# A change to a kernel

A Trainium2 kernel in raw Bass. Each change is traced through the code before it is run; then its result is given, and at the end why.

## The inputs

From the reference program:

~~~python
D_MODEL = 1024
BATCH = 1
SEQ = 512
DEPTH = 2
CHUNK = 64
Q_BLOCK = 128
N_BUCKETS = 32
MAX_DISTANCE = 128
EPS = 1e-6
A_HEADS = D_MODEL // 256
A_QK_DIM = 64
A_V_DIM = 2 * A_QK_DIM
A_WIDTH = A_HEADS * A_V_DIM
CONV_CH = D_MODEL // 2
CONV_WIDTH = 31
EVEN_IN = 3 * A_WIDTH + 2 * CONV_CH
GLA_HEADS = 4
GLA_KEY = D_MODEL // 2
GLA_VAL = D_MODEL
GLA_DK = GLA_KEY // GLA_HEADS
GLA_DV = GLA_VAL // GLA_HEADS
GATE_RANK = 16
GATE_TAU = 16.0
ODD_IN = 2 * GLA_KEY + 2 * GLA_VAL + GATE_RANK
PEER_HEADS = 8
N_KEYS = 128
N_EXPERTS = N_KEYS * N_KEYS
PEER_TOPK = 16
PEER_KEY_DIM = 256
PEER_HALF = PEER_KEY_DIM // 2
TOKEN_BLOCK = 128
kernel_name = "hybrid_diffattn_conformer_gla_peer"
_drawn_inputs = setup_inputs
def setup_inputs(seed: int = 0) -> dict:
    key = jax.random.key(seed)
    ks = iter(jax.random.split(key, 32))
    f32 = jnp.float32
    n_even = (DEPTH + 1) // 2
    n_odd = DEPTH // 2
    def nrm(shape, scale):
        return jax.random.normal(next(ks), shape, f32) * scale
    def gain(shape):
        return 1.0 + nrm(shape, 0.02)
    return {
        "x": nrm((BATCH, SEQ, D_MODEL), 1.0),
        "rel_bias": nrm((N_BUCKETS, A_HEADS), 0.1),
        "ln_mix": gain((DEPTH, D_MODEL)),
        "ln_ffn": gain((DEPTH, D_MODEL)),
        "even_w_in": nrm((n_even, D_MODEL, EVEN_IN), D_MODEL ** -0.5),
        "lam_q1": nrm((n_even, A_QK_DIM), 0.1),
        "lam_k1": nrm((n_even, A_QK_DIM), 0.1),
        "lam_q2": nrm((n_even, A_QK_DIM), 0.1),
        "lam_k2": nrm((n_even, A_QK_DIM), 0.1),
        "subln_g": gain((n_even, A_V_DIM)),
        "conv_w": nrm((n_even, CONV_WIDTH, CONV_CH), CONV_WIDTH ** -0.5),
        "conv_b": nrm((n_even, CONV_CH), 0.02),
        "conv_ln_g": gain((n_even, CONV_CH)),
        "conv_ln_b": nrm((n_even, CONV_CH), 0.02),
        "even_w_out": nrm((n_even, A_WIDTH + CONV_CH, D_MODEL), (A_WIDTH + CONV_CH) ** -0.5),
        "odd_w_in": nrm((n_odd, D_MODEL, ODD_IN), D_MODEL ** -0.5),
        "w_gate2": nrm((n_odd, GATE_RANK, GLA_KEY), GATE_RANK ** -0.5),
        "b_gate2": nrm((n_odd, GLA_KEY), 0.1),
        "gla_norm_g": gain((n_odd, GLA_DV)),
        "odd_w_out": nrm((n_odd, GLA_VAL, D_MODEL), GLA_VAL ** -0.5),
        "peer_w_query": nrm((DEPTH, D_MODEL, PEER_HEADS * PEER_KEY_DIM), D_MODEL ** -0.5),
        "peer_sub_keys": nrm((DEPTH, PEER_HEADS, 2, N_KEYS, PEER_HALF), PEER_HALF ** -0.5),
        "peer_u": nrm((DEPTH, N_EXPERTS, D_MODEL), D_MODEL ** -0.5),
        "peer_v": nrm((DEPTH, N_EXPERTS, D_MODEL), 0.25),
        "ln_final": gain((D_MODEL,)),
    }
def setup_inputs(seed=0):
    import zlib
    import numpy as np
    out = dict(_drawn_inputs(seed))
    spreads = {}
    factors = {'lam_q1': 63.302,
     'conv_ln_g': 2.825,
     'conv_ln_b': 3.035,
     'gla_norm_g': 14.551,
     'ln_final': 8.117,
     'ln_ffn': 3.034,
     'subln_g': 2.951}
    for name, (base, spread) in spreads.items():
        noise = np.random.default_rng([zlib.crc32(name.encode()), seed]).standard_normal(out[name].shape)
        drawn = base * np.exp(spread * noise) if base else spread * noise
        out[name] = __import__('jax').numpy.asarray(drawn.astype(out[name].dtype))
    for name, factor in factors.items():
        out[name] = (out[name] * factor).astype(out[name].dtype)
    return out
~~~

## The kernel

This version passes the check below. Parts that the changes do not touch are left out, as marked.

~~~python
import math
from contextlib import ExitStack
import numpy as np
import concourse.bass as bass
from concourse import mybir
F32 = mybir.dt.float32
BF16 = mybir.dt.bfloat16
U32 = mybir.dt.uint32
ALU = mybir.AluOpType
ACT = mybir.ActivationFunctionType
AX = mybir.AxisListType.X
P = 128
D = 1024
T = 512
KD = D // P
TT = T // P
# ... lines 17 to 31 left out
PH = 8
TOPK = 16
NK = 128
REL = 640
TPG = 4
NG = NK // TPG
STREAM = 2 * NK
RING = 8
CHK = 32
GT = 1
TD = T - GT * P
DT = TT - GT
NCK = TD // CHK
BT = 8
NB = TD // BT
# ... lines 47 to 55 stand in the diff
C_CONVB = C_CONVW + CT * TAPS
C_LNG = C_CONVB + CT
# ... lines 58 to 61 left out
K_ID = 0
# ... lines 63 to 70 left out
A_XS = 16384
A_PICK = 20480
A_X = A_PICK + 3 * TT * P
A_GR = A_X + 4096 + 3072 + 256
A_SMALL = A_GR + 2 * TPG * TD
A_RING = A_SMALL + 2176
ARENA = A_RING + NBUF * D
def build(nc, x_d, cols_d, const_d, hot_d, relb_d, wmix_d, wz_d, wg2_d, wq_d, u_d, ur0_d, ur1_d, v0_d, v1_d,
          gffn_d, lnf_d, out_d):
    gate_d = nc.dram_tensor("gate_scratch", [NG, P, NST, TPG * CHK], F32).ap()
    h_d = nc.dram_tensor("h_scratch", [NG, P, TPG * TD], F32).ap()
    ur_d, v_d = (ur0_d, ur1_d), (v0_d, v1_d)
    vr_d = [v.rearrange("n g (q d) -> (n g q) d", q=TPG) for v in v_d]
    skew_d = nc.dram_tensor("skew_scratch", [HEADS, P, REL], F32).ap()
    with ExitStack() as ctx:
        def sb(name, shape, dt=F32):
            return ctx.enter_context(nc.sbuf_tensor(name, shape, dt))
        def sem(name):
            return ctx.enter_context(nc.semaphore(name))
        x = sb("x_res", [P, TT, D])
        xnT = sb("xnT", [P, KD, T])
        xnh = sb("xnh", [P, KD, TD], BF16)
        xnl = sb("xnl", [P, KD, TD], BF16)
# ... lines 94 to 117 left out
        arena = sb("arena", [P, ARENA])
        ps = ctx.enter_context(nc.psum_tensor("ps", [P, 8, 512], F32))
        def view(at, *shape):
            n = int(np.prod(shape))
            v = arena[:, at:at + n]
            if len(shape) == 1:
                return v
            names = "abcde"[:len(shape)]
            return v.rearrange(f"p ({' '.join(names)}) -> p {' '.join(names)}", **dict(zip(names[1:], shape[1:])))
# ... lines 127 to 131 left out
        ident = const[:, K_ID:K_ID + P]
# ... lines 133 to 139 left out
        xs = view(A_XS, TT, D)
        xg = xs[:, 0]
        hst = [view(A_XS + D + TPG * TD * s, TPG, TD) for s in range(2)]
        hsf = [view(A_XS + D + TPG * TD * s, TPG * TD) for s in range(2)]
        picks = view(A_PICK, 3, TT, P)
        pk = viewb(A_GR + TPG * TD, 4, TD)
        ring = [view(A_RING + D * s, D) for s in range(NBUF)]
# ... lines 147 to 186 left out
        gbc = view(o + 4096, D)
        eq = viewb(o + 3072, TT * TOPK, TOPK, 2)
        mul = viewb(o + 4096, TT * TOPK, TOPK, 2)
        half = viewb(o + 3072, TT * TOPK, TOPK // 2, 2)
        quarter = viewb(o + 3072 + 512, TT * TOPK, TOPK // 4, 2)
        eighth = viewb(o + 3072 + 768, TT * TOPK, TOPK // 8, 2)
        assert o + 5120 <= A_GR
        o = A_SMALL
        val = view(o, TT, 2, TOPK)
        idx = view(o + 128, TT, 2, TOPK)
        cval = view(o + 256, TT, TOPK)
        cidx = view(o + 320, TT, TOPK)
        rank = [view(o + 384 + 64 * s, TT * TOPK) for s in range(2)]
        ranks = view(o + 384, 2 * TT * TOPK)
        idx_2 = viewb(o + 512, 2, TT, TOPK, 2)
        rank_2 = viewb(o + 640, TT * TOPK, 2)
        ex = view(o + 512, TT * PH, TOPK)
        esm = view(o + 1024, TT * PH)
        erc = view(o + 1056, TT * PH)
        gt = view(o + 1088, TT, P)
        pos = [view(o + 1600 + 64 * s, TT * TOPK) for s in range(3)]
        eidx = view(o + 1792, P).bitcast(U32)
        hg = view(o + 1920, P)
        cf = view(o + 2048, P)
        assert o + 2176 <= A_RING
        gst = [xnT[:].rearrange("p k t -> p (k t)").rearrange("p (g q) -> p g q", g=NG), view(A_X, NG, TPG * CHK)]
        oh = viewb(A_X + 4096, 3, 2, BT * P)
# ... lines 214 to 224 stand in the diff
        rest_in = sem("rest_in")
        zeros_ready = sem("zeros_ready")
# ... lines 227 to 240 left out
        xs_ready = sem("xs_ready")
# ... lines 242 to 286 left out
        tile_used = sem("tile_used")
        gelu_done = sem("gelu_done")
# ... lines 289 to 310 left out
        gat_in = [sem(f"gat_in{s}") for s in range(NBUF)]
        gat_free = sem("gat_free")
        hg_ready = sem("hg_ready")
# ... lines 314 to 330 left out
        after = [1, 0]
        @block.sync
        def _(sp):
# ... lines 334 to 356 left out
            def peer_loads(L):
                T0, G0 = STREAM * L, 2 * NG * L
                def head_load(h):
                    sp.wait_ge(s_done, h + (PH * L + 1))
# ... lines 361 to 367 left out
                for q in range(TPG):
                    sp.dma_start(raw[0][:, q], u_d[L, 0][:, q * D:(q + 1) * D]).then_inc(first_in[q], 16)
                sp.dma_start(rawf[1], u_d[L, 1]).then_inc(raw_in[1], 16)
                sp.dma_start(gbc, gffn_d[L]).then_inc(gbc_in, 16)
# ... lines 372 to 375 left out
                with sp.Fori(0, PH - 1) as h:
# ... lines 377 to 379 left out
                with sp.Fori(PH - 1, 2 * PH - 1) as h:
                    for s in range(2):
                        stream_load(u_d[L, h * 2 + (2 + s)], h * 2 + (2 + s), s)
                def gates_load(g, s):
# ... lines 384 to 389 stand in the diff
                gates_load(NG - 1, 1)
                stream_load(v_d[L][:, NG - 1], NG + 1, 1)
                for s in range(2):
                    sp.wait_ge(h_out[s], 16 * ((NG // 2 - 1) * (L + 1) + 1))
                with sp.Fori(0, NG // 2 - 1) as i:
# ... lines 395 to 404 left out
            skewed = bass.AP(skew_d.tensor, P - 1, [[REL - 1, P], [P * REL, HEADS], [1, T]])
# ... lines 406 to 413 left out
            sp.wait_ge(tile_used, STREAM + RING)
# ... lines 415 to 422 left out
            for tt in range(TT):
                sp.wait_ge(xs_ready, 4 * TT + tt + 1)
                sp.dma_start(out_d[tt * P:(tt + 1) * P], f_y[:, tt]).then_inc(y_out, 16)
            sp.wait_ge(y_out, 16 * TT)
# ... lines 427 to 447 stand in the diff
            act.sem_inc(gelu_done, 2)
            for s in range(2):
                act.dma_start(prime[s:s + 1], const_d[s:s + 1, 0:P]).then_inc(h_out[s], 16)
                act.dma_start(prime[2 + s:3 + s], const_d[s:s + 1, 0:P]).then_inc(g_out[s], 16)
            def norm_tile(k, tt):
# ... lines 453 to 456 left out
                act.activation((m_xs if k == 0 else xs)[:, tt], x[:, tt], ACT.Square, accum_out=ss[:, tt:tt + 1])
                act.drain()
                act.activation(std[:, tt:tt + 1], ss[:, tt:tt + 1], ACT.Sqrt, bias=epsc[:], scale=1.0 / D).then_inc(norm_std, 1)
# ... lines 460 to 560 left out
            def mixer1():
# ... lines 562 to 568 left out
                act.activation(g_z, ps[:, j % 2], ACT.Identity, bias=ident[:, RANK:RANK + 1]).then_inc(p_free, 1)
# ... lines 570 to 625 left out
            def arrival(L, n):
                return 16 * (16 * 2 * L + n // RING + 1 - (L + 1) * (n % RING == 0))
# ... lines 628 to 632 left out
            def peer(L):
                T0, G0 = STREAM * L, 2 * NG * L
                def ahead(n):
                    if n < TPG:
                        act.wait_ge(first_in[n], 16 * (L + 1))
                    split_hi(T0 + n, n % RING, arrival(L, n) if n >= TPG and n % TPG == 0 else None)
# ... lines 639 to 645 left out
                def tile(n, between=None):
                    c = n // TPG
# ... lines 648 to 659 stand in the diff
                    act.activation(qT.rearrange("p a b -> p (a b)"), ps[:, 2:4].rearrange("p a b -> p (a b)"),
                                   ACT.Copy).then_inc(q_out, 1)
                def scores_out(h):
                    act.wait_ge(s_done, h + (PH * L + 2))
                    act.wait_ge(topk_done, h + (PH * L + 1))
                    act.activation(sc.rearrange("p a s n -> p (a s n)"), ps[:, 4:6].rearrange("p a b -> p (a b)"),
                                   ACT.Copy).then_inc(s_out, 1)
                def gates_out(b):
                    c, at = b // 4, 2 + 2 * (b % 2)
                    act.wait_ge(g_built, NB * L + b + 3)
                    if b % 4 == 0:
                        act.wait_ge(g_out[c % 2], 16 * (NST // 2 * L + c // 2 + 1))
                    act.activation(gst[c % 2].rearrange("p g (q t) -> p (g q) t", q=TPG)[:, :, (b % 4) * BT:(b % 4 + 1) * BT],
                                   ps[:, at:at + 2].rearrange("p a (t n) -> p n (a t)", t=4),
                                   ACT.Copy).then_inc(g_read, 1)
                    if b % 4 == 3 and c < NST:
                        act.wait_ge(g_read, NB * L + b + 3)
                        act.dma_start(gate_d[:, :, c].rearrange("g p q -> p g q"), gst[c % 2]).then_inc(g_out[c % 2], 16)
                def high(k):
                    s = k % 2
                    act.wait_ge(cf_ready, NG * L + k + 1)
                    act.wait_ge(tile_used, T0 + NK + TPG * (k + 1))
                    act.activation(chi[s].rearrange("p a b -> p (a b)"), hst[s].rearrange("p a b -> p (a b)"),
                                   ACT.Copy).then_inc(chi_ready, 1)
                for n in range(NK):
                    if n < RING:
                        tile(n, {0: queries_out, 1: scores_out}.get(n))
                    else:
                        tile(n, {1: queries_out, 2: scores_out}.get(n % RING) if n < NK // 2 else None)
                    if B0 <= n < B0 + NB:
                        gates_out(n - B0)
                    if n >= TPG and n % TPG == 1 and n // TPG - 1 < NG - 2:
                        h_store(n // TPG - 1)
                    if n == NK // 2 + 4:
                        act.wait_ge(ge_sub, L + 1)
                        act.activation(ex, ex, ACT.Exp).then_inc(ge_exp, 1)
                    if n == NK // 2 + 7:
                        act.wait_ge(pick_tr, 3 * L + 1)
# ... lines 698 to 703 stand in the diff
                    if k:
                        high(k)
                    if k + 1 < NG:
                        for q in range(AHEAD - TPG if k == 0 else 0, TPG):
                            ahead(NK + TPG * (k + 1) + q)
                    if k == HG_GROUP:
                        act.wait_ge(hg_ready, L + 1)
                        act.activation(hg, hg, ACT.Gelu_apprx_tanh).then_inc(hg_act, 1)
# ... lines 712 to 718 left out
        def _(dve):
# ... lines 720 to 723 left out
            def norm_tile(k, tt):
# ... lines 725 to 727 left out
                dve.tensor_scalar((m_xs if k == 0 else xs)[:, tt], x[:, tt], rstd[:, tt:tt + 1], None, ALU.mult).then_inc(xs_ready, 1)
# ... lines 729 to 735 left out
            def norm_split(k, tt):
                norm_high(k, tt)
                if tt >= GT:
# ... lines 739 to 743 left out
                    dve.tensor_tensor(xnl[:, :, at], src, xnh[:, :, at], ALU.subtract).then_inc(xn_split, 1)
            outs = [0]
            def project_out(m):
                for step, (tt, dh) in enumerate(out_steps[m]):
# ... lines 748 to 751 left out
                    dve.tensor_tensor(xp, xp, ps[:, j % 2], ALU.add).then_inc(o_free, 1)
# ... lines 753 to 757 left out
            def mixer0():
# ... lines 759 to 765 left out
                dve.tensor_scalar(relb8[:], relb[:].unsqueeze(2).to_broadcast([32, HEADS, 32]), QK ** 0.5, None, ALU.mult).then_inc(prep, 1)
# ... lines 767 to 803 left out
                def logits(u):
# ... lines 805 to 807 left out
                    for s in range(2):
                        dve.tensor_tensor_reduce(m_e[u % 3][:, s, 0:n], ps[:, 2 + 2 * (u % 2) + s, 0:n], m_bias[:, h, T - n:T],
                                                 -(QK ** -0.5), 3e38, ALU.add, ALU.min, nmax[:, u, s:s + 1]).then_inc(l_read, 1)
                    dve.drain().then_inc(nm_ready, 1)
                def combine(u):
# ... lines 813 to 819 left out
                    dve.scalar_tensor_tensor(e1, e2, ratio[:, u:u + 1], e1, ALU.mult, ALU.add).then_inc(p_ready, 1)
                def values_out(u):
                    dve.wait_ge(ao_done, u + 1)
                    dve.tensor_scalar(m_ao[:, u // HEADS, (u % HEADS) * DV:(u % HEADS + 1) * DV], ps[:, 7, 0:DV],
                                      einv[:, u, 0:1], None, ALU.mult).then_inc(ao_out, 1)
                def scale_heads(tt):
                    for h in range(HEADS):
                        u = HEADS * tt + h
                        a = m_ao[:, tt, h * DV:(h + 1) * DV]
                        dve.tensor_scalar(a, a, hrstd[:, u:u + 1], None, ALU.mult).then_inc(heads_ready, 1)
# ... lines 830 to 834 left out
                dve.tensor_tensor(m_sig[:, 0], m_sig[:, 0], m_sig[:, 1], ALU.add).then_inc(conv_done, 1)
                for u in range(16):
                    combine(u)
                    if u == 0:
                        dve.wait_ge(st_done, 1)
                        for ct in range(CT):
                            dve.scalar_tensor_tensor(m_y[:, ct], ps[:, 7], -1.0 / (CT * P), m_y[:, ct],
                                                     ALU.mult, ALU.add).then_inc(yc_ready, 1)
# ... lines 843 to 846 left out
                    if u == 1:
# ... lines 848 to 851 left out
                        dve.tensor_tensor(m_sig[:, 2], m_sig[:, 2], m_sig[:, 3], ALU.add).then_inc(sq_sum, 1)
# ... lines 853 to 858 left out
                    if u == 5:
                        for ct in range(CT):
                            dve.tensor_tensor(m_y[:, ct], m_y[:, ct], m_rs, ALU.mult).then_inc(cn_ready, 1)
# ... lines 862 to 874 left out
            def mixer1():
                dve.wait_ge(lg_abs, 1)
                dve.tensor_tensor(g_nla, g_rl, g_ab, ALU.add).then_inc(nla_ready, 1)
                for tt in range(TT):
                    dve.wait_ge(p_free, U0 + 1 + TT + HEADS + TT + 1 + tt + 1)
                    dve.tensor_tensor(g_k[:, tt], g_k[:, tt], g_dec[:, tt], ALU.mult).then_inc(kdec_ready, 1)
                def states(n):
                    hp, i = n // TT, n % TT
                    dve.wait_ge(kv_done, n + 1)
                    for c in (2 * i, 2 * i + 1):
                        for h in (2 * hp, 2 * hp + 1):
# ... lines 886 to 888 left out
                            else:
                                dve.wait_ge(st_ready, 4 * n + h % 2 + (1 if c % 2 else -1))
                                dve.scalar_tensor_tensor(g_st[:, c, h], g_st[:, c - 1, h], dcy[:, h, c:c + 1], kv,
                                                         ALU.mult, ALU.add).then_inc(st_ready, 1)
                def gated_heads(tt):
                    dve.wait_ge(go_ss, HEADS * (tt + 1))
                    dve.wait_ge(p_free, U0 + 1 + TT + HEADS + TT + 1 + TT + 2 * TT + TT + tt + 1)
                    for b in range(2):
                        g = g_g[:, tt, b * 512:(b + 1) * 512]
                        dve.tensor_tensor(g, g, ps[:, 4 + 2 * (tt % 2) + b], ALU.mult).then_inc(go_out, 1)
                def scale_heads(tt):
# ... lines 900 to 904 left out
                    for h in range(HEADS):
                        g = g_g[:, tt, h * DVG:(h + 1) * DVG]
                        dve.tensor_scalar(g, g, hrstd[:, tt * HEADS + h:tt * HEADS + h + 1], None,
                                          ALU.mult).then_inc(heads_ready, 1)
# ... lines 909 to 929 left out
            def arrival(L, n):
                return 16 * (16 * 2 * L + n // RING + 1 - (L + 1) * (n % RING == 0))
            def split_lo(n, s, first):
# ... lines 933 to 935 left out
                dve.tensor_tensor(lo[:, s], raw[s // TPG][:, s % TPG], hi[:, s], ALU.subtract).then_inc(lo_ready, 1)
            def peer(L):
                T0, G0 = STREAM * L, 2 * NG * L
                def ahead(n):
                    if n < TPG:
                        dve.wait_ge(first_in[n], 16 * (L + 1))
                    split_lo(T0 + n, n % RING, arrival(L, n) if n >= TPG and n % TPG == 0 else None)
                norm_split(2 * L + 1, TT - 1)
                for n in range(AHEAD):
                    ahead(n)
# ... lines 946 to 969 stand in the diff
                    pairs = [(tt, s) for tt in range(TT) for s in range(2)]
# ... lines 971 to 977 stand in the diff
                        dve.max(val[:, tt, s, 0:8], sc[:, tt, s])
                    dve.drain()
                    for tt, s in pairs:
                        dve.max_index(idx[:, tt, s, 0:8].bitcast(U32), val[:, tt, s, 0:8], sc[:, tt, s])
                        dve.match_replace(sc2[:, tt, s], val[:, tt, s, 0:8], sc[:, tt, s], -3e38)
                    dots(1 if h else 0)
                    dve.drain()
                    for tt, s in pairs:
                        dve.max(val[:, tt, s, 8:16], sc2[:, tt, s])
                    dve.drain()
# ... lines 988 to 994 stand in the diff
                    dve.memset(cand[:, :, 64:80], -3e38)
                    for first, rows, width in ((0, 4, TOPK), (4, TOPK - 4, 4)):
# ... lines 997 to 999 left out
                        dve.tensor_tensor(cand[:, :, at:at + rows * width].rearrange("p t (a b) -> p t a b", a=rows),
                                          a, b, ALU.add)
                    dve.drain()
# ... lines 1003 to 1009 stand in the diff
                        dve.match_replace(cand2[:, tt], cval[:, tt, 0:8], cand[:, tt], -3e38)
                    dve.drain()
# ... lines 1012 to 1018 stand in the diff
                    dve.tensor_copy(picks[:, 2, :, h * TOPK:(h + 1) * TOPK], cval)
                    dve.drain()
                    ci = cidx.rearrange("p a k -> p (a k)").bitcast(U32)
                    side, shift, low = [p.bitcast(U32) for p in pos]
                    dve.tensor_scalar(side, ci, 6, None, ALU.logical_shift_right)
                    dve.drain()
                    dve.tensor_scalar(shift, side, -2.0, 4.0, ALU.mult, ALU.add)
                    dve.tensor_scalar(low, side, -12.0, 15.0, ALU.mult, ALU.add)
                    dve.drain()
# ... lines 1028 to 1034 stand in the diff
                    dve.tensor_copy(rank_2.rearrange("p a c -> p (a c)"), ranks.bitcast(U32))
                    dve.drain()
                    dve.tensor_tensor(eq, iota_2[:, 0:TOPK].unsqueeze(1).to_broadcast([P, TT * TOPK, TOPK, 2]),
                                      rank_2.unsqueeze(2).to_broadcast([P, TT * TOPK, TOPK, 2]), ALU.is_equal)
                    dve.drain()
                    dve.tensor_tensor(mul.rearrange("p (x k) r c -> p x k (r c)", x=2 * TT),
                                      eq.rearrange("p (x k) r c -> p x k (r c)", x=2 * TT),
                                      idx_2.rearrange("p s t r c -> p (s t) (r c)").unsqueeze(2)
                                      .to_broadcast([P, 2 * TT, TOPK // 2, 2 * TOPK]), ALU.mult)
                    ahead(RING * h + 13)
                    dve.drain()
                    for src, dst, n in ((mul, half, 8), (half, quarter, 4), (quarter, eighth, 2)):
                        dve.tensor_tensor(dst.rearrange("p a r c -> p a (r c)"), src[:, :, 0:n].rearrange("p a r c -> p a (r c)"),
                                          src[:, :, n:2 * n].rearrange("p a r c -> p a (r c)"), ALU.add)
                        dve.drain()
                    found = view(A_PICK, 2 * TT, P)[:, :, h * TOPK:(h + 1) * TOPK].rearrange("p x (k c) -> p x k c", c=2)
                    ends = eighth.rearrange("p (x k) r c -> p x k r c", x=2 * TT)
                    last = dve.tensor_tensor(found, ends[:, :, :, 0], ends[:, :, :, 1], ALU.add)
                    last.then_inc(topk_done, 1)
                    dve.drain()
# ... lines 1055 to 1060 stand in the diff
                top = pv[:, :, 0:1].to_broadcast([P, TT * PH, TOPK])
                dve.tensor_tensor(ex, pv, top, ALU.subtract).then_inc(ge_sub, 1)
                for n in range(6, 11):
                    ahead(NK // 2 + n)
                    if n < 9:
                        dots(2)
                dve.wait_ge(ge_exp, L + 1)
                dve.tensor_reduce(esm, ex, AX, ALU.add)
                dve.drain()
                dve.reciprocal(erc, esm)
                dve.drain()
                dve.tensor_tensor(gt.rearrange("p a (h k) -> p (a h) k", h=PH), ex,
# ... lines 1073 to 1078 stand in the diff
                dve.tensor_tensor(pk[:, 3], ps[:, 7, 0:TD], pk[:, 2], ALU.subtract)
                dve.wait_ge(pick_i, L + 1)
                dve.drain()
                def along(k, b):
                    v = pk[:, k, b * BT:(b + 1) * BT].rearrange("p (a c) -> p a c", c=2)
                    return v.unsqueeze(2).to_broadcast([P, BT // 2, P, 2])
                def hots(b):
                    hot = [oh[:, k, b % 2].rearrange("p (a n c) -> p a n c", n=P, c=2) for k in range(3)]
                    every = iota_2[:].unsqueeze(1).to_broadcast([P, BT // 2, P, 2])
                    dve.wait_ge(g_built, NB * L + b + 1)
# ... lines 1089 to 1091 left out
                    dve.tensor_tensor(hot[2], hot[1], along(3, b), ALU.mult)
                    dve.tensor_tensor(hot[1], hot[1], along(2, b), ALU.mult).then_inc(oh_ready, 1)
                def scale(k):
                    s, g = k % 2, (k + NG - 2) % NG
                    if k < 2:
                        dve.wait_ge(gelu_done, NK * L + TPG * (g + 1) + 2)
                    dve.wait_ge(gh_in[s], (32 * (NG // 2) - 16) * L + 16 + 32 * (k // 2))
                    h4 = hst[s].rearrange("p q (c t) -> p q c t", t=CHK)
                    early = h4[:, :, 0:NST]
                    dve.tensor_tensor(early, early, gr[s].rearrange("p c q t -> p q c t"), ALU.mult)
                    dve.wait_ge(g_read, NB * (L + 1) + 2)
                    for c in range(2):
                        late = h4[:, :, NST + c]
                        dve.tensor_tensor(late, late, gst[c][:, g].rearrange("p (q t) -> p q t", q=TPG), ALU.mult)
                    dve.drain().then_inc(cf_ready, 1)
# ... lines 1107 to 1113 stand in the diff
                    if n == NK - 4:
                        scale(0)
                    if n == NK - 2:
                        low(0)
                    if B0 <= n < B0 + NB:
# ... lines 1119 to 1124 stand in the diff
                dots(1)
                low(1)
                for k in range(NG):
                    if k > 1:
                        scale(k)
                        if k > HG_GROUP:
                            sums(1)
                        else:
                            dots(1)
                        low(k)
                    if 0 < k < NG - 1:
                        for q in range(TPG):
                            ahead(NK + TPG * (k + 1) + q)
                    if k < HG_GROUP:
# ... lines 1139 to 1150 stand in the diff
                for tt in range(GT, TT):
                    dve.wait_ge(out_done, DT * L + tt)
                    xp = x[:, tt].rearrange("p (a b) -> p a b", a=2)
                    dve.tensor_tensor(xp, xp, ps[:, 2 * tt:2 * tt + 2], ALU.add).then_inc(x_new, 1)
# ... lines 1155 to 1164 left out
            def closing(tt):
# ... lines 1166 to 1170 left out
                dve.scalar_tensor_tensor(f_y[:, tt], x[:, tt], rstd[:, tt:tt + 1], f_g, ALU.mult,
                                         ALU.mult).then_inc(xs_ready, 1)
# ... lines 1173 to 1177 left out
        def _(pe):
            pe.sem_inc(tile_used, RING)
# ... lines 1180 to 1183 left out
            def turned(k, tt):
# ... lines 1185 to 1190 left out
                pe.wait_ge(xs_ready, TT * k + tt + 1)
# ... lines 1192 to 1248 left out
            def mixer0():
# ... lines 1250 to 1280 left out
                for bank, c in zip(banks, (0, 2)):
                    first_half(bank, c, slice(T // 2, T)).then_inc(p_done, 1)
# ... lines 1283 to 1490 left out
            def peer(L):
# ... lines 1492 to 1497 left out
                halves = slice(0, T // 2), slice(T // 2, T)
                pe.wait_ge(wq_in, 16 * (PH * L + 1))
# ... lines 1500 to 1508 left out
                def tile(first, j):
                    n = first + (T0 + j)
                    pe.wait_ge(hi_ready, n + 1)
                    pe.wait_ge(lo_ready, n + 1)
                    pe.wait_ge(gelu_done, first + (NK * L + j + 1))
                    j %= RING
# ... lines 1515 to 1523 stand in the diff
                    for tt in range(TT):
                        for s in range(2):
# ... lines 1526 to 1531 left out
                for j in range(1, RING):
                    tile(0, j)
                for h in range(1, PH):
                    tile(h * RING, 0)
                    pe.wait_ge(wq_in, h * 16 + 16 * (PH * L + 1))
                    for s in range(2):
                        last = queries(s, slice(0, T))
                    last.then_inc(q_done, 1)
                    tile(h * RING, 1)
                    scores(h)
                    for j in range(2, RING):
                        tile(h * RING, j)
                for j in range(B0 - NK // 2):
                    tile(0, NK // 2 + j)
                    if j == RING - 1:
                        pe.wait_ge(topk_done, PH * (L + 1) + 1)
                        for k in range(2):
                            for tt in range(GT, TT):
                                last = pe.transpose(ps[:, 6 - k, (tt - GT) * P:(tt - GT + 1) * P], picks[:, k, tt], ident)
                            last.then_inc(pick_tr, 1)
                    if j == RING:
                        pe.wait_ge(ge_ready, L + 1)
                        for tt in range(GT, TT):
                            last = pe.transpose(ps[:, 7, (tt - GT) * P:(tt - GT + 1) * P], gt[:, tt], ident)
                        last.then_inc(pick_tr, 1)
                def batch(first, b):
                    n = first + (NB * L + b)
                    pe.wait_ge(oh_ready, n + 1)
                    pe.wait_ge(g_read, n + 1)
                    hot = [oh[:, k, b % 2].rearrange("p (a n c) -> p a n c", n=P, c=2) for k in range(3)]
                    for t in range(BT):
                        g = ps[:, 2 + 2 * (b % 2) + t // 4, (t % 4) * P:(t % 4 + 1) * P]
                        first, high, low = [k[:, t // 2, :, t % 2] for k in hot]
# ... lines 1565 to 1574 stand in the diff
                def products(s, q, tt, stop, start=False):
                    ch = chi[s][:, q, tt * P:(tt + 1) * P]
# ... lines 1577 to 1582 left out
                def group(i, s, opens=False):
                    pe.wait_ge(clo_ready, i * 2 + (NG * L + s + 3))
                    for q in range(TPG):
                        n = i * RING + (T0 + NK + TPG * s + q)
# ... lines 1587 to 1675 left out
~~~

## The check

Each version is built for the chip and then run in the instruction-level simulator with its race detector on. The run must end, and the outputs must be finite and agree with the reference within bounds. A version can fail by a data race, a semaphore race, a deadlock, NaN or inf, wrong values, a read of memory that it has not written, or a refusal by the build. The simulator fills memory that was never written with NaN and refuses most reads of bytes that still belong to an earlier tile.

## Change 1, to the kernel above

~~~diff
--- before.py
+++ after.py
@@ -47,9 +47,21 @@
 NBUF = 5
 NST = NCK - 2
 B0 = NK // 2 + 12
-HG_GROUP = 4
+HG_GROUP = 7
 CAND = 128
 AHEAD = 6
+EX = 32
+TU = TD - EX
+EXJ = P // EX
+EXK = TOPK // EXJ
+E_LO = P - EX
+U_JOBS = []
+for _h in range(4):
+    U_JOBS += [("main", _h * TOPK + _k) for _k in range(TOPK)] + [("extra", _h * EXK + _k) for _k in range(EXK)]
+U_JOBS += [("extra", 4 * EXK + _k) for _k in range((PH - 4) * EXK)]
+U_JOBS += [("main", 4 * TOPK + _k) for _k in range((PH - 4) * TOPK)]
+NU = len(U_JOBS)
+JOBS = NU + P
 C_GAIN = 0
 C_SUBG = C_GAIN + 4 * KD
 C_CONVW = C_SUBG + 1
@@ -214,11 +226,27 @@
         gr_at = [A_GR, A_GR + TPG * TD]
         gr = [view(at, NST, TPG, CHK) for at in gr_at]
         grf = [view(at, NST, TPG * CHK) for at in gr_at]
+        xg_ex = view(A_GR, D)
+        spare = [A_GR + NST * TPG * CHK, A_GR + TPG * TD + NST * TPG * CHK]
+        e_move = view(spare[0], EXJ - 1, PH * EXK).bitcast(U32)
+        eidx_ex = view(spare[0] + (EXJ - 1) * PH * EXK, PH * EXK).bitcast(U32)
+        hg_ex = view(spare[0] + EXJ * PH * EXK, PH * EXK)
+        act_ex = view(spare[1], EXJ, PH * EXK)
+        assert EXJ * PH * EXK + PH * EXK <= TPG * (TD - NST * CHK)
         c_at = [A_X + 4096, A_X + 4096 + TPG * TD]
         chi = [viewb(at, TPG, TD) for at in c_at]
         clo = [viewb(at + TPG * TD // 2, TPG, TD) for at in c_at]
         f_g = view(0, D)
         f_y = view(4096, TT, D)
+        xg_ex_in = sem("xg_ex_in")
+        e_ready_ex = sem("e_ready_ex")
+        shift_in = [sem(f"shift_in{s}") for s in range(2)]
+        hg_ex_ready = sem("hg_ex_ready")
+        hg_ex_act = sem("hg_ex_act")
+        act_ex_in = sem("act_ex_in")
+        coef_ex = sem("coef_ex")
+        coef_ex_tr = sem("coef_ex_tr")
+        h_ones = sem("h_ones")
         ident_in = sem("ident_in")
         cols_in = sem("cols_in")
         relb_in = sem("relb_in")
@@ -384,6 +412,7 @@
                     sp.dma_start(grf[s], gate_d[g]).then_inc(gh_in[s], 16)
                 for s in range(2):
                     sp.wait_ge(g_out[s], 16 * (NST // 2 * (L + 1) + 1))
+                sp.wait_ge(hg_ex_ready, L + 1)
                 gates_load(NG - 2, 0)
                 stream_load(v_d[L][:, NG - 2], NG, 0)
                 sp.wait_ge(g_read, NB * (L + 1) + 2)
@@ -427,21 +456,41 @@
         @block.gpsimd
         def _(pool):
             pool.memset(m_up[:, :, 0:TAPS - 1], 0.0).then_inc(pool_prep, 1)
-            def gather(L, g):
-                n = 2 * P * L + g
+            def gather(L, i):
+                n = JOBS * L + i
+                kind, g = U_JOBS[i] if i < NU else ("sum", i - NU)
                 if n >= NBUF:
                     pool.wait_ge(gat_free, n - NBUF + 1)
-                if g < P and g % TOPK == 0:
+                if kind == "main" and g % TOPK == 0:
                     pool.wait_ge(eidx_ready, PH * L + g // TOPK + 1)
-                at = bass.IndirectOffsetOnAxis(ap=eidx[:, g % P:g % P + 1], axis=0)
-                pool.indirect_dma_start(ring[n % NBUF], None, ur_d[L] if g < P else vr_d[L], at).then_inc(gat_in[n % NBUF], 16)
-            for g in range(2 * P):
-                gather(0, g)
+                if kind == "extra" and g % EXK == 0:
+                    h = g // EXK
+                    pool.wait_ge(shift_in[h % 2], 16 * (EXJ - 1) * (PH // 2 * L + h // 2 + 1))
+                col = eidx_ex[:, g:g + 1] if kind == "extra" else eidx[:, g:g + 1]
+                at = bass.IndirectOffsetOnAxis(ap=col, axis=0)
+                pool.indirect_dma_start(ring[n % NBUF], None, vr_d[L] if kind == "sum" else ur_d[L], at).then_inc(gat_in[n % NBUF], 16)
+            def shift(L, h):
+                pool.wait_ge(e_ready_ex, 2 * (PH * L + h + 1))
+                at = slice(h * EXK, (h + 1) * EXK)
+                for j in range(EXJ - 1):
+                    pool.dma_start(eidx_ex[j * EX:(j + 1) * EX, at], e_move[E_LO:P, j, at]).then_inc(shift_in[h % 2], 16)
+            def rows_for_extras(L):
+                pool.wait_ge(xs_ready, TT * (2 * L + 2))
+                for j in range(EXJ):
+                    pool.dma_start(xg_ex[j * EX:(j + 1) * EX], xs[E_LO:P, TT - 1]).then_inc(xg_ex_in, 16)
+            def gathers(L):
+                rows_for_extras(L)
+                shifts = {U_JOBS.index(("main", h * TOPK)): h for h in range(4)}
+                shifts.update({U_JOBS.index(("extra", (h - 1) * EXK)): h for h in range(4, PH)})
+                for i in range(JOBS):
+                    if i in shifts:
+                        shift(L, shifts[i])
+                    gather(L, i)
+            gathers(0)
             pool.wait_ge(tile_used, STREAM + RING)
-            pool.wait_ge(gat_free, 2 * P)
+            pool.wait_ge(gat_free, JOBS)
             pool.memset(g_z, 0.0).then_inc(pool_prep, 1)
-            for g in range(2 * P):
-                gather(1, g)
+            gathers(1)
         @block.scalar
         def _(act):
             act.sem_inc(g_read, 2)
@@ -648,12 +697,15 @@
                     ahead(n + AHEAD)
                     if n % TPG == 0:
                         act.wait_ge(h_out[c % 2], 16 * ((NG // 2 - 1) * L + c // 2 + 1))
+                    if n == TPG:
+                        act.wait_ge(xg_ex_in, 16 * EXJ * (L + 1))
                     if between:
                         between(n // RING)
                     act.wait_ge(tile_used, T0 + n + 1 + RING)
-                    act.activation(hst[c % 2][:, n % TPG], ps[:, n % 2, 0:TD], ACT.Gelu_apprx_tanh).then_inc(gelu_done, 1)
+                    act.activation(hst[c % 2][:, n % TPG, 0:TU], ps[:, n % 2, 0:TU], ACT.Gelu_apprx_tanh).then_inc(gelu_done, 1)
                 def h_store(c):
                     act.wait_ge(gelu_done, NK * L + TPG * (c + 1) + 2)
+                    act.wait_ge(h_ones, 2 * (L + 1))
                     act.dma_start(h_d[c], hsf[c % 2]).then_inc(h_out[c % 2], 16)
                 def queries_out(h):
                     act.wait_ge(q_done, h + (PH * L + 1))
@@ -698,6 +750,13 @@
                         act.activation(pk[:, 0], ps[:, 6, 0:TD], ACT.Copy)
                         act.wait_ge(pick_tr, 3 * L + 2)
                         act.activation(pk[:, 1], ps[:, 5, 0:TD], ACT.Copy).then_inc(pick_i, 1)
+                    if n == B0 + 16:
+                        act.wait_ge(hg_ex_ready, L + 1)
+                        act.activation(hg_ex, hg_ex, ACT.Gelu_apprx_tanh).then_inc(hg_ex_act, 1)
+                    if n == B0 + 17:
+                        act.wait_ge(hg_ex_act, L + 1)
+                        for j in range(EXJ):
+                            act.dma_start(act_ex[E_LO:P, j], hg_ex[j * EX:(j + 1) * EX]).then_inc(act_ex_in, 16)
                     if n == NK - 3:
                         high(0)
                 for k in range(NG):
@@ -946,24 +1005,34 @@
                 dve.wait_ge(gbc_in, 16 * (L + 1))
                 dve.tensor_tensor(xg, xg, gbc, ALU.mult)
                 dve.drain()
+                dve.wait_ge(xg_ex_in, 16 * EXJ * (L + 1))
+                dve.tensor_tensor(xg_ex, xg_ex, gbc, ALU.mult)
+                for q in range(2):
+                    dve.memset(hst[q][:, :, TU:TD], 1.0).then_inc(h_ones, 1)
+                dve.drain()
                 taken = [0]
+                left = {"main": P, "extra": PH * EXK}
                 def taken_in():
-                    n = 2 * P * L + taken[0]
+                    n = JOBS * L + taken[0]
                     taken[0] += 1
                     dve.wait_ge(gat_in[n % NBUF], 16 * (n // NBUF + 1))
-                    return ring[n % NBUF], (n % P)
+                    return ring[n % NBUF]
                 def dots(count):
                     for _ in range(count):
-                        if taken[0] < P:
-                            row, g = taken_in()
-                            dve.tensor_tensor_reduce(row, row, xg, 1.0, 0.0, ALU.mult, ALU.add,
-                                                     hg[:, g:g + 1]).then_inc(gat_free, 1)
-                            if taken[0] == P:
-                                dve.drain().then_inc(hg_ready, 1)
+                        if taken[0] < NU:
+                            kind, g = U_JOBS[taken[0]]
+                            row = taken_in()
+                            by, to = (xg, hg) if kind == "main" else (xg_ex, hg_ex)
+                            dve.tensor_tensor_reduce(row, row, by, 1.0, 0.0, ALU.mult, ALU.add,
+                                                     to[:, g:g + 1]).then_inc(gat_free, 1)
+                            left[kind] -= 1
+                            if left[kind] == 0:
+                                dve.drain().then_inc(hg_ready if kind == "main" else hg_ex_ready, 1)
                 def sums(count):
                     for _ in range(count):
-                        if taken[0] < 2 * P:
-                            row, g = taken_in()
+                        if taken[0] < JOBS:
+                            g = taken[0] - NU
+                            row = taken_in()
                             dve.scalar_tensor_tensor(x[:, 0], row, cf[:, g:g + 1], x[:, 0], ALU.mult, ALU.add).then_inc(gat_free, 1)
                             dve.drain()
                 for h in range(PH):
@@ -971,7 +1040,7 @@
                     ahead(RING * h + 6)
                     ahead(RING * h + 7)
                     late = 0 < h < PH - 1
-                    dots(3 if h else 0)
+                    dots(4 if late else 3 if h else 0)
                     dve.wait_ge(s_out, h + (PH * L + 1))
                     ahead(RING * h + 8)
                     for tt, s in pairs:
@@ -988,7 +1057,7 @@
                     ahead(RING * h + 9)
                     for tt, s in pairs:
                         dve.max_index(idx[:, tt, s, 8:16].bitcast(U32), val[:, tt, s, 8:16], sc2[:, tt, s])
-                    dots(2 if late else 0)
+                    dots(2 if late else 1 if h else 0)
                     dve.drain()
                     for s in range(2):
                         dve.tensor_copy(idx_2[:, s], idx[:, :, s].bitcast(U32).unsqueeze(3).to_broadcast([P, TT, TOPK, 2]))
@@ -1003,7 +1072,7 @@
                     for tt in range(TT):
                         dve.max(cval[:, tt, 0:8], cand[:, tt])
                     ahead(RING * h + 10)
-                    dots(1 if late else 0)
+                    dots(1 if h else 0)
                     dve.drain()
                     for tt in range(TT):
                         dve.max_index(cidx[:, tt, 0:8].bitcast(U32), cval[:, tt, 0:8], cand[:, tt])
@@ -1012,7 +1081,7 @@
                     for tt in range(TT):
                         dve.max(cval[:, tt, 8:16], cand2[:, tt])
                     ahead(RING * h + 11)
-                    dots(1 if late else 0)
+                    dots(1 if h else 0)
                     dve.drain()
                     for tt in range(TT):
                         dve.max_index(cidx[:, tt, 8:16].bitcast(U32), cval[:, tt, 8:16], cand2[:, tt])
@@ -1028,7 +1097,7 @@
                     dve.tensor_tensor(side, ci, shift, ALU.logical_shift_right)
                     dve.tensor_tensor(rank[1].bitcast(U32), ci, low, ALU.bitwise_and)
                     ahead(RING * h + 12)
-                    dots(1 if late else 0)
+                    dots(1 if h else 0)
                     dve.drain()
                     dve.tensor_scalar(rank[0].bitcast(U32), side, TOPK - 1, None, ALU.bitwise_and)
                     dve.drain()
@@ -1055,6 +1124,13 @@
                     at = slice(h * TOPK, (h + 1) * TOPK)
                     dve.scalar_tensor_tensor(eidx[:, at], picks[:, 0, 0, at], float(NK), picks[:, 1, 0, at],
                                              ALU.mult, ALU.add).then_inc(eidx_ready, 1)
+                    mine = [picks[E_LO:P, s, TT - 1, at] for s in range(2)]
+                    near = slice(h * EXK, (h + 1) * EXK)
+                    moved = [p[:, 0:(EXJ - 1) * EXK].rearrange("p (j k) -> p j k", j=EXJ - 1) for p in mine]
+                    dve.scalar_tensor_tensor(e_move[E_LO:P, :, near], moved[0], float(NK), moved[1],
+                                             ALU.mult, ALU.add).then_inc(e_ready_ex, 1)
+                    dve.scalar_tensor_tensor(eidx_ex[E_LO:P, near], mine[0][:, (EXJ - 1) * EXK:], float(NK), mine[1][:, (EXJ - 1) * EXK:],
+                                             ALU.mult, ALU.add).then_inc(e_ready_ex, 1)
                     dots(3 if late else 0)
                 dve.drain()
                 pv = picks[:, 2].rearrange("p a (h k) -> p (a h) k", h=PH)
@@ -1073,6 +1149,7 @@
                                   erc.unsqueeze(2).to_broadcast([P, TT * PH, TOPK]), ALU.mult).then_inc(ge_ready, 1)
                 for n in range(11, 13):
                     ahead(NK // 2 + n)
+                    dots(3)
                 dve.wait_ge(pick_tr, 3 * L + 3)
                 dve.tensor_copy(pk[:, 2], ps[:, 7, 0:TD])
                 dve.drain()
@@ -1107,7 +1184,22 @@
                 def low(k):
                     dve.wait_ge(chi_ready, NG * L + k + 1)
                     dve.tensor_tensor(clo[k % 2], hst[k % 2], chi[k % 2], ALU.subtract).then_inc(clo_ready, 1)
+                def extra_gates():
+                    dve.wait_ge(act_ex_in, 16 * EXJ * (L + 1))
+                    g4 = gt[E_LO:P, TT - 1].rearrange("p (h j k) -> p h j k", h=PH, j=EXJ)
+                    a4 = act_ex[E_LO:P].rearrange("p j (h k) -> p h j k", h=PH)
+                    dve.tensor_tensor(g4, g4, a4, ALU.mult).then_inc(coef_ex, 1)
+                def extra_turned():
+                    dve.wait_ge(coef_ex_tr, L + 1)
+                    dve.tensor_copy(pk[:, 2, TU:TD], ps[:, 6, 0:EX])
+                    dve.drain()
+                    dve.tensor_tensor(pk[:, 3, TU:TD], ps[:, 6, 0:EX], pk[:, 2, TU:TD], ALU.subtract)
+                    dve.drain()
                 for n in range(NK // 2 + 7, NK):
+                    if n == B0 + 28:
+                        extra_gates()
+                    if n == B0 + NB - EX // BT:
+                        extra_turned()
                     if B0 <= n < B0 + NB:
                         hots(n - B0)
                     ahead(n + AHEAD)
@@ -1119,6 +1211,8 @@
                         dots(n % 2)
                     elif B0 <= n < NK - 2:
                         dots(2)
+                    elif n < B0:
+                        dots(1)
                 for q in range(AHEAD - TPG, TPG):
                     ahead(NK + TPG + q)
                 scale(1)
@@ -1139,12 +1233,12 @@
                         dots(4 if k else 3)
                     else:
                         if k == HG_GROUP:
-                            assert taken[0] == P
+                            assert taken[0] == NU
                             dve.wait_ge(hg_act, L + 1)
                             dve.tensor_tensor(cf, hg, gt[:, 0], ALU.mult)
                             dve.drain()
-                        sums(4)
-                assert taken[0] == 2 * P
+                        sums(5 if k % 2 else 4)
+                assert taken[0] == JOBS
                 dve.drain().then_inc(x_new, 1)
                 if L == 0:
                     norm_tile(2, 0)
@@ -1515,9 +1609,9 @@
                     for kd in range(KD):
                         uh = hi[:, j, kd * P:(kd + 1) * P]
                         ul = lo[:, j, kd * P:(kd + 1) * P]
-                        pe.matmul(ps[:, j % 2, 0:TD], uh, xnh[:, kd], start=kd == 0, stop=False)
-                        pe.matmul(ps[:, j % 2, 0:TD], uh, xnl[:, kd], start=False, stop=False)
-                        last = pe.matmul(ps[:, j % 2, 0:TD], ul, xnh[:, kd], start=False, stop=kd == KD - 1)
+                        pe.matmul(ps[:, j % 2, 0:TU], uh, xnh[:, kd, 0:TU], start=kd == 0, stop=False)
+                        pe.matmul(ps[:, j % 2, 0:TU], uh, xnl[:, kd, 0:TU], start=False, stop=False)
+                        last = pe.matmul(ps[:, j % 2, 0:TU], ul, xnh[:, kd, 0:TU], start=False, stop=kd == KD - 1)
                     last.then_inc(tile_used, 1)
                 def scores(h):
                     pe.wait_ge(q_out, h + (PH * L + 1))
@@ -1565,10 +1659,15 @@
                         pe.matmul(g, first, high, start=True, stop=False)
                         last = pe.matmul(g, first, low, start=False, stop=True)
                     last.then_inc(g_built, 1)
-                with pe.Fori(0, NB // RING) as i:
+                with pe.Fori(0, NB // RING - 1) as i:
                     for j in range(RING):
                         tile(i * RING, B0 + j)
                         batch(i * RING, j)
+                pe.wait_ge(coef_ex, L + 1)
+                pe.transpose(ps[:, 6, 0:EX], gt[E_LO:P, TT - 1], ident[E_LO:P, E_LO:P]).then_inc(coef_ex_tr, 1)
+                for j in range(RING):
+                    tile(NB - RING, B0 + j)
+                    batch(NB - RING, j)
                 for j in range(B0 + NB, NK):
                     tile(0, j)
                 pe.wait_ge(g_read, NB * (L + 1) + 2)
~~~

### Trace

Step 1. Hunks in order.
- Constants: HG_GROUP 4→7; EX=32, TU=352, EXJ=4, EXK=4, E_LO=96; U_JOBS with NU=160, JOBS=288.
- Allocation: xg_ex, e_move, eidx_ex, hg_ex, act_ex in the A_GR area; ten new semaphores.
- SP: a wait on hg_ex_ready before `gates_load(NG - 2, 0)`.
- Pool: job-ordered gathers, `shift`, `rows_for_extras`.
- ACT: xg_ex_in wait at n=4, Gelu on 0:TU, h_ones wait, hg_ex Gelu at n=92, act_ex DMAs at n=93.
- DVE: xg_ex gain, ones in hst, new dots counts, extra indices, extra_gates, extra_turned, sums(5/4).
- PE: N=352 matmuls; a transpose into bank 6 between batches 39 and 40.

Step 2. Space. gr[0] takes A_GR+0..1280 and gr[1] +1536..2816. The spare pieces are +1280..1536 and +2816..3072. e_move takes 96 words, eidx_ex 32, hg_ex 32: 160 ≤ 256. act_ex takes 128 of 256. pk starts at +1536, is bf16, and ends by +2304, clear of act_ex. xg_ex takes +0..1024, inside gr[0]. Could the gate load land on xg_ex while dots still read it? `sp.wait_ge(hg_ex_ready, L + 1)` precedes the load, and its increment is on a DVE drain after the last extra dot. Closed.

Step 3. xs against hst. hst[0] is A_XS+1024..2560 and hst[1] +2560..4096; xs[:,3] is +3072..4096, so hst[1] covers it. Pool copies `xs[E_LO:P, TT - 1]` after xs_ready reaches 8 (L=0) or 16 (L=1), which all four norm tiles supply. ACT first writes hst[1] at n=4, behind xg_ex_in ≥ 64(L+1). DVE waits the same before both memsets. ACT's tiles 0..3 write hst[0], which misses xs[:,3]. PE reads of xs by transposes should precede `norm_split(2L+1, TT-1)`; its wait line is left out, but hst was overwritten under the same cover before. Other mixer users of A_GR are not printed.

Step 4. Ones. memset fills columns 352..383 of both hst slots and ACT writes only 0:352. h_store waits h_ones ≥ 2(L+1), so stored groups carry ones; groups 30 and 31 stay in hst with their ones. Columns 352..383 are chunk 11, the late c=1 chunk, so scale multiplies 1 by the gate. For these tokens the gate must already contain the activation.

Step 5. Index layout. e_move[p,j,k] is built from slots h·16+j·4+k for j=0..2; eidx_ex on partitions 96..127 gets slots 12..15. Pool moves j to partitions 32j..32j+31. xg_ex holds tokens 96..127 on each quadrant. hg_ex[32j+p, 4h+k] therefore pairs with act_ex[96+p, j, 4h+k], and g4/a4 match as h j k. All DVE SBUF inputs there start at 96, the same quadrant.

Step 6. shift_in parity. Can shift h+2 fill the wait for h? Positions: shifts 0,1,2,3 before jobs 0,20,40,60; shift 4 before job 76, shifts 5,6,7 before 80,84,88. Extras of heads 0..7 wait at jobs 16,36,56,76,80,84,88,92. Shift 4 (sem 0) comes after the job-56 wait. Shift 5 (sem 1) comes after job 76's wait for shift 3; shift 6 after job 80's; shift 7 after job 84's. Never are two shifts of one parity open. Thresholds are 48·(4L+h//2+1), three DMAs of 16 each; the full totals mean landed data.

Step 7. Does DVE ask for a job whose index it has not yet produced? Per-head dots from the printed calls: h=0 none; h=1..6: 4+1+2+1+1+1 = 10 before the index, then 3; h=7: 3+1+1+1+1+1 = 8. Taken before index(h): h=1 10, h=2 23, h=3 36, h=4 49, h=5 62, h=6 75, h=7 86. Available: h=1 20, h=2 40, h=3 60. At h=4, 76 jobs precede shift 4. At h=5, 80 precede shift 5. At h=6, 84 precede shift 6. At h=7, 88 precede shift 7, which needs e_ready_ex of head 7. 86 ≤ 88, so no cycle, with a margin of two jobs. Left-out lines 997-999 sit in the candidate block, between a loop header and a tensor_tensor using `at`, `a`, `b`, so they presumably define those.

Step 8. Extras end at job 95. After the heads 86, plus 3·2 = 92, plus 2·3 = 98: hg_ex_ready fires before DVE's n=71 loop. ACT at n=92 can proceed and hg_ex_act orders its DMAs at 93. DVE consumes act_ex at n=104.

Step 9. The asserts. 98, plus n=71..75: 103; odd n in 76..123 adds 24: 127; n=124,125 add 4: 131; `dots(1)`: 132. Then k=0 adds 3, k=1..6 add 24 and the dots(1) for k=2..7 add 6: 165, capped at 160 by `taken[0] < NU`. The assert at k=7 holds. Sums: 13 odd k ×5 + 12 even ×4 + 24 ones = 137 ≥ 128, capped. The final assert 288 holds.

Step 10. hg_act at k=7: DVE has done scale(7), low(7) and ahead for group 8 when it waits. ACT needs cf_ready for 7 and hg_ready, whose last main dot came by k=6. No circle appears.

Step 11. Bank 6. PE writes ps[:,6,0:32] after coef_ex. ACT's earlier bank-6 read increments pick_i, which DVE awaited before extra_gates. batch uses banks 2..5 and tile 0..1. DVE reads bank 6 at n=120, before hots(44); tokens 352..383 are batches 44..47. Later product writes to bank 6 follow g_read for batch 47, which needs oh_ready after extra_turned. The [32,128] input and 32×32 identity start at partition 96, a legal row tile, output [128,32].

Step 12. Would PE's coef_ex wait deadlock against DVE n=120? DVE raises coef_ex at n=104 and PE needs only hots(39) and splits through 115 before its transpose; DVE has passed both. gt is modified after pick_tr 3L+3, so the first transpose is done. pk[:,2] is drained before pk[:,3] reads it, then drained again before hots.

Step 13. Reuse in layer 1. gat_in and gat_free use n = 288L+i, and Pool waits gat_free ≥ 288 before continuing. e_move, eidx_ex and hg_ex readers are covered through gat_in and act_ex_in. Closed.

Step 14. Weighing: no fault is found. The riskiest new dependence is the job order against the head loop, closed by 86 ≤ 88 at head 7; the riskiest access is xg_ex under gr[0], closed by `sp.wait_ge(hg_ex_ready, L + 1)`. The residue is the unprinted mixer layout of A_GR. The forecast is a pass.

Verdict before the run: it passes the check (chance of passing: 82 in 100).

### Result

The version passed the check. It also gave the right result on a Trainium2 chip.

## Why change 1 passed

A near version failed with a data race:

~~~text
RaceCondition: Single-core race (core 0)
WRITE(arena) without proper synchronization with prior op READ(arena) that updates xg_ex_in to 64, but this WRITE only waited on xg_ex_in >= 0. The prior op is SDMA packets on SWDGE queue 0 (qPoolDynamic) engines 0,1,2,3,4,5,6,7,8,9,10,11,12,13,14,15 (#3 on engine 0).
Prior Instruction I-460 :  PL DMACopy out=[dt.float32@arena_set+3851008:[[39808, 32], [1, 1024]]] in=[dt.float32@arena_set+3841024:[[39808, 32], [1, 1024]]] queue=qPoolDynamic mode=Copy oob_is_err=True cce_op=AluOpType.bypass single_packet=False ant_dge_precooked=False  update:S[xg_ex_in]+=16
[cut]
~~~

From that version to this one:

~~~diff
--- before.py
+++ after.py
@@ -241,5 +241,5 @@
         xg_ex_in = sem("xg_ex_in")
         e_ready_ex = sem("e_ready_ex")
-        shift_in = sem("shift_in")
+        shift_in = [sem(f"shift_in{s}") for s in range(2)]
         hg_ex_ready = sem("hg_ex_ready")
         hg_ex_act = sem("hg_ex_act")
@@ -465,5 +465,6 @@
                     pool.wait_ge(eidx_ready, PH * L + g // TOPK + 1)
                 if kind == "extra" and g % EXK == 0:
-                    pool.wait_ge(shift_in, 16 * (EXJ - 1) * (PH * L + g // EXK + 1))
+                    h = g // EXK
+                    pool.wait_ge(shift_in[h % 2], 16 * (EXJ - 1) * (PH // 2 * L + h // 2 + 1))
                 col = eidx_ex[:, g:g + 1] if kind == "extra" else eidx[:, g:g + 1]
                 at = bass.IndirectOffsetOnAxis(ap=col, axis=0)
@@ -473,5 +474,5 @@
                 at = slice(h * EXK, (h + 1) * EXK)
                 for j in range(EXJ - 1):
-                    pool.dma_start(eidx_ex[j * EX:(j + 1) * EX, at], e_move[E_LO:P, j, at]).then_inc(shift_in, 16)
+                    pool.dma_start(eidx_ex[j * EX:(j + 1) * EX, at], e_move[E_LO:P, j, at]).then_inc(shift_in[h % 2], 16)
             def rows_for_extras(L):
                 pool.wait_ge(xs_ready, TT * (2 * L + 2))
@@ -697,4 +698,6 @@
                     if n % TPG == 0:
                         act.wait_ge(h_out[c % 2], 16 * ((NG // 2 - 1) * L + c // 2 + 1))
+                    if n == TPG:
+                        act.wait_ge(xg_ex_in, 16 * EXJ * (L + 1))
                     if between:
                         between(n // RING)
~~~

The place that could most easily break is the source of the Pool copies. `rows_for_extras` reads `xs[E_LO:P, TT - 1]`, at A_XS+3072..4096, and `hst[1]` occupies A_XS+2560..4096. So the copies read bytes that ACT's Gelu results soon replace.

In the near version's message, subtracting 96 rows of 39808 leaves source offset 19456 = 16384+3072, and destination 29440 = A_GR. That is the fourth copy, j=3, whose increment brings `xg_ex_in` to 64. The unordered write "only waited on xg_ex_in >= 0". The message as printed omits the writer. It is likely ACT's write of `hst[1]`, because DVE waits on `xg_ex_in` before its gain multiply and its memsets. Tile 4's row ends before 19456, so the first overlap is tile 5.

The line that keeps this version right is `act.wait_ge(xg_ex_in, 16 * EXJ * (L + 1))` under `if n == TPG`, placed before ACT's first write of slot 1. The rule comes from the message and the Trainium skill's DMA page: only the full completion count shows that a DMA has finished.

The other differing lines split `shift_in` by parity. Shift 5 is issued before job 80 waits for shift 4, so with one semaphore its increments could have filled that wait. That fault was not shown by any run.

The trace in hindsight. The forecast was right. Step 3 decided it: it placed `xs[:,3]` under `hst[1]`, found ACT's first write of that slot at n=4, and named `xg_ex_in` ≥ 64(L+1). Step 6 closed the other line that differs, with shift positions 76, 80, 84 and 88.

One detail of step 11 is false: ACT's bank-6 read, `act.activation(pk[:, 0], ps[:, 6, 0:TD], ACT.Copy)`, increments nothing. `pick_i` is raised by the bank-5 read that follows it in ACT's in-order queue, so the ordering that step 11 needs still holds. The recount agrees: 86 ≤ 88 jobs at head 7, then 98, 132 and 165 capped at 160, and 137 ≥ 128 sums.

Step 14 named other places as riskiest, although step 3 had closed the one that broke nearby. Steps 3 and 14 left the unprinted transpose wait and the mixer's use of A_GR open, and step 7 presumed lines 997-999; the simulator pass settles these for the checker. The separate chip result shows right output there.

To carry over. When a new DMA reads a buffer that aliases another one, find every engine that later writes the alias and check that each waits for the DMA's full count, or waits for an engine that has already waited for it. Where several DMAs share a semaphore, check whether a later one is issued before the earlier one's wait.
